# A change to a kernel

A Trainium2 kernel in Tile. Each change is traced through the code before it is run; then its result is given, and at the end why.

## The inputs

From the reference program:

~~~python
D_MODEL = 1024
BATCH = 1
SEQ = 256
DEPTH = 2
DEC_BATCH = 8
DEC_SEQ = 4
PAST_LEN = 2048
PAGE_SIZE = 128
N_MIXERS = 2
N_GDN_LAYERS = (DEPTH + 1) // 2
N_SSM_LAYERS = DEPTH // 2
CONV_WIDTH = 4
EPS = 1e-6
GDN_QK_HEADS = 8
GDN_V_HEADS = 16
GDN_HEAD_DIM = 128
GDN_QK_DIM = GDN_QK_HEADS * GDN_HEAD_DIM
GDN_V_DIM = GDN_V_HEADS * GDN_HEAD_DIM
GDN_CONV_DIM = 2 * GDN_QK_DIM + GDN_V_DIM
GDN_PROJ = GDN_CONV_DIM + GDN_V_DIM + 2 * GDN_V_HEADS
GDN_CHUNK = 64
SSM_D_INNER = 2 * D_MODEL
SSM_HEAD_DIM = 64
SSM_HEADS = SSM_D_INNER // SSM_HEAD_DIM
SSM_GROUPS = 4
SSM_STATE = 128
SSM_CONV_DIM = SSM_D_INNER + 2 * SSM_GROUPS * SSM_STATE
SSM_PROJ = SSM_D_INNER + SSM_CONV_DIM + SSM_HEADS
SSM_CHUNK = 64
FFN_HIDDEN = ((-(-8 * D_MODEL // 3) + 255) // 256) * 256
kernel_name = "hybrid_gdn_ssd_adaln_decode_step"
~~~

The reference program's inputs, by name, type and shape:

~~~text
x_prompt: float32 [1, 256, 1024]
x_sample: float32 [8, 4, 1024]
c_prompt: float32 [1, 1024]
c_sample: float32 [8, 1024]
state_gdn: float32 [1, 8, 16, 128, 128]
state_gdn_conv: float32 [1, 8, 3, 4096]
state_ssm: float32 [1, 8, 32, 64, 128]
state_ssm_conv: float32 [1, 8, 3, 3072]
w_mod: float32 [2, 1024, 6144]
b_mod: float32 [2, 6144]
norm_mix: float32 [2, 1024]
norm_ffn: float32 [2, 1024]
norm_final: float32 [1024]
gdn_w_in: float32 [1, 1024, 6176]
gdn_conv_w: float32 [1, 4, 4096]
gdn_a_log: float32 [1, 16]
gdn_dt_bias: float32 [1, 16]
gdn_norm: float32 [1, 128]
gdn_w_out: float32 [1, 2048, 1024]
ssm_w_in: float32 [1, 1024, 5152]
ssm_conv_w: float32 [1, 4, 3072]
ssm_conv_b: float32 [1, 3072]
ssm_a_log: float32 [1, 32]
ssm_dt_bias: float32 [1, 32]
ssm_d: float32 [1, 32]
ssm_norm: float32 [1, 2048]
ssm_w_out: float32 [1, 2048, 1024]
ffn_w_gate_up: float32 [2, 1024, 5632]
ffn_w_down: float32 [2, 2816, 1024]
~~~

## The kernel

This version passes the check below. Parts that the changes do not touch are left out, as marked.

~~~python
from contextlib import ExitStack, contextmanager
import concourse.bass as bass
import concourse.tile as tile
from concourse import mybir
from concourse._compat import with_exitstack
F32 = mybir.dt.float32
F32R = mybir.dt.float32r
I32 = mybir.dt.int32
AF = mybir.ActivationFunctionType
ALU = mybir.AluOpType
ADD, SUB, MUL, MIN, MAX = ALU.add, ALU.subtract, ALU.mult, ALU.min, ALU.max
P = 128
NP_ = 256
NS = 32
NT = NP_ + NS
NB = 8
DM = 1024
KD = DM // P
# ... lines 19 to 22 left out
def tile_hybrid_step(ctx: ExitStack, tc: tile.TileContext, I, O):
# ... lines 24 to 26 left out
    wp = ctx.enter_context(tc.tile_pool(name="wp", bufs=1))
    psd = ctx.enter_context(tc.tile_pool(name="psd", bufs=3, space=bass.MemoryType.PSUM))
    psm = ctx.enter_context(tc.tile_pool(name="psm", bufs=2, space=bass.MemoryType.PSUM))
    half = []
    pss = ctx.enter_context(tc.tile_pool(name="pss", bufs=1, space=bass.MemoryType.PSUM))
    dram = ctx.enter_context(tc.tile_pool(name="dram", bufs=1, space=bass.MemoryType.DRAM))
    def pm(shape, name, tag="f"):
        if tag == "m" and half:
            if len(half) == 1:
                half.append(psm.tile([P, 512], F32, tag="m", name=name))
                t = half[1][:, 0:256]
            else:
                t = half.pop()[:, 256:512]
# ... lines 40 to 50 left out
    def mm(out, lhsT, rhs, start=True, stop=True):
        return T.matmul(out, lhsT=lhsT, rhs=rhs, start=start, stop=stop)
    def burst(calls):
        first = calls[0]()
        with tc.issue_after(first.ins), tc.high_priority(offset=4000):
# ... lines 56 to 65 left out
            return S.activation(out=out, in_=a, func=f, bias=bias, scale=scale)
        else:
            return S.activation(out=out, in_=a, func=f, bias=bias, scale=scale, accum_out=accum)
    def cp(out, a):
        S.activation(out=out, in_=a, func=AF.Copy)
    ident = const.tile([P, P], F32, name="ident")
    ones = const.tile([P, P], F32, name="ones")
    triU = const.tile([P, P], F32, name="triU")
    mKQ = const.tile([P, 2, P], F32, name="mKQ")
    mS = const.tile([P, 2, P], F32, name="mS")
    lstS = const.tile([P, P], F32, name="lstS")
    strict32 = const.tile([P, 32], F32, name="strict32")
    eps = const.tile([P, 1], F32, name="eps")
    def sel(ap, pattern, base, cm, op=ALU.is_ge, fill=0.0):
        G.affine_select(out=ap, in_=ap, pattern=pattern, compare_op=op, fill=fill, base=base,
                        channel_multiplier=cm)
    G.memset(ident, 0.0)
    sel(ident, [[-1, P]], 0, 1, ALU.not_equal, 1.0)
    csT = const.tile([P, KD, 32], F32, name="csT")
    G.memset(csT, 0.0)
    G.memset(ones, 1.0)
    G.memset(eps, EPS)
    G.memset(triU, 1.0)
    sel(triU, [[1, P]], 0, -1)
    G.memset(mKQ, 1.0)
    sel(mKQ[:, 1, :], [[1, P]], 0, -1)
    sel(mKQ[:, 0, :].rearrange("p (b i) -> p b i", i=32), [[32, 4], [0, 32]], -1, -1)
    G.memset(mS, 1.0)
    G.memset(lstS, 1.0)
    for m, b0, c0, c1 in ((mS[:, 0, :], -1, 1, -1), (mS[:, 1, :], 0, 1, -1), (lstS[:, :], -1, -1, 1)):
        mv = m.rearrange("p (b t) -> p b t", t=4)
        sel(m, [[c0, P]], b0, c1)
        sel(mv, [[-4, 32], [0, 4]], 0, 1)
        sel(mv, [[4, 32], [0, 4]], 3, -1)
    lastS = const.tile([P, P], F32, name="lastS")
    G.memset(lastS, 1.0)
    sel(lastS, [[0, P]], -127, 1)
    G.memset(strict32, 1.0)
    for b in range(4):
        sel(strict32[32 * b:32 * b + 32], [[1, 32]], -1, -1)
    x = const.tile([P, KD, NT], F32, name="x")
    hh = const.tile([P, KD, NT], F32R, name="hh")
    hl = const.tile([P, KD, NT], F32R, name="hl")
    vT = [const.tile([P, P], F32, name=f"vT{i}") for i in range(4)]
    bmodT = vT[0][:, 0:96].rearrange("p (l s k) -> p l s k", l=2, s=6)
    nmix = lambda l: vT[0][:, 96 + 8 * l:104 + 8 * l]
    nffn = lambda l: vT[0][:, 112 + 8 * l:120 + 8 * l]
    nfin = vT[2][:, 120:128]
    cwg = vT[1].rearrange("p (w r) -> p w r", w=4)
    cws = vT[2][:, 0:120].rearrange("p (w r) -> p w r", w=5)
    nwssm = vT[3][:, 0:16]
    nwg = vT[3][:, 16:17]
    def raw_tile(name):
# ... lines 119 to 129 stand in the diff
                burst([lambda q=q, k=k, r=r_: mm(pmod[32 * q:32 * q + 32, :], csT[:, k, :], r[:, 256 * q:256 * q + 256],
# ... lines 131 to 137 stand in the diff
        pt = pm([P, 2, P], "pt")
        for h in range(2):
            T.transpose(pt[:, h, :], mt[:, h * P:(h + 1) * P], ident)
        tt(m.rearrange("p (q h) r -> p h q r", h=2),
           pt.rearrange("p h (q r) -> p h q r", q=4)[:, :, :, 0:9],
           bmodT[:, l, s, :].rearrange("p (q h) -> p h q", h=2).unsqueeze(3).to_broadcast([P, 2, 4, 9]), ADD)
        if s in (1, 4):
            nw = nmix(l) if s == 1 else nffn(l)
            stt(m, m, 1.0, nw.unsqueeze(2).to_broadcast([P, KD, 9]), ADD, MUL)
        yield
    mod = {(l, s): const.tile([P, KD, 9], F32, name=f"modT{l}{s}") for l in range(2) for s in range(6)}
    todo = []
    def queue_mods(l, ss_):
        for s in ss_:
            todo.append(mod_steps(l, s, mod[l, s]))
    done = [0]
    def fill(n=1):
        while n > 0 and todo:
            try:
                next(todo[0])
                n -= 1
                done[0] += 1
            except StopIteration:
                todo.pop(0)
    def ensure(rounds):
        fill(8 * rounds - done[0])
    neaS = const.tile([P, 32], F32, name="neaS")
    lnw = const.tile([P, 1], F32, name="lnw")
    class Norm:
        def add(self, k):
            if k == 0:
                self.acc = wp.tile([P, NT], F32, tag="acc", name="acc", bufs=1)
                act(self.acc, x[:, k, :], AF.Square)
                return
            sq = sqt("sq")
            act(sq, x[:, k, :], AF.Square)
            if k < KD - 1:
                tt(self.acc, self.acc, sq, ADD)
                if k == 3:
                    act(lnw, self.acc[:, 0:1], AF.Ln, bias=eps)
                return
            self.ss = pm([P, NT], "ss", "f" if half else "m")
            mm(self.ss, ones, self.acc, stop=False)
            self.mm = mm(self.ss, ones, sq, start=False)
        def rstd(self):
            r = wp.tile([P, NT], F32, tag="rs", name="rs", bufs=1)
            act(r, self.ss, AF.Ln, bias=eps, scale=1.0 / DM)
            act(r, r, AF.Exp, scale=-0.5)
            return r
        def apply(self, A, B, u=None, W=None, c0=0, at=()):
            r = None if u is not None else self.rstd()
            t = sqt("hs")[:, 0:256].rearrange("p (k t) -> p k t", k=KD)
            t4 = t.rearrange("p k (b t) -> p k b t", t=4)
            xs = (x if u is None else u)[:, :, NP_:NT].rearrange("p k (b t) -> p k b t", t=4)
            bc = lambda a: a[:, :, 1:9].unsqueeze(3).to_broadcast([P, KD, NB, 4])
            tt(t4, xs, bc(A), MUL)
            if u is None:
                tt(t, t, r[:, NP_:NT].unsqueeze(1).to_broadcast([P, KD, NS]), MUL)
            tt(t4, t4, bc(B), ADD)
            cp(hh[:, :, NP_:NT], t)
            tt(hl[:, :, NP_:NT], t, hh[:, :, NP_:NT].bitcast(F32), SUB)
            for k in range(KD):
                for i, a_ in enumerate(at):
                    if a_ == k:
                        load_early(W, c0, 4 * i, 4)
                if u is None:
                    v = sqt("hu")[:, 0:NP_]
                    stt(v, x[:, k, 0:NP_], A[:, k, 0:1], r[:, 0:NP_], MUL, MUL)
                    h = act(hh[:, k, 0:NP_], v, AF.Identity, bias=B[:, k, 0:1])
                    last = stt(hl[:, k, 0:NP_], v, B[:, k, 0:1], hh[:, k, 0:NP_].bitcast(F32), ADD, SUB)
                else:
                    v = u[:, k, 0:NP_]
                    ts(v, v, A[:, k, 0:1], B[:, k, 0:1], MUL, ADD)
                    cp(hh[:, k, 0:NP_], v)
                    tt(hl[:, k, 0:NP_], v, hh[:, k, 0:NP_].bitcast(F32), SUB)
            if u is None:
                self.after = [h, last]
        @contextmanager
        def behind(self):
            with tc.issue_after(self.after[0].ins), tc.issue_after(self.after[1].ins), \
                    tc.issue_after(self.mm.ins):
# ... lines 219 to 225 left out
    def chunk_load(W, c0, k0, nk, off=100):
        r = raw_tile("rw")
        n = nk * 256
        SY.dma_start(r[:, :n].rearrange("p (k c) -> p k c", c=256),
                     W[k0 * P:(k0 + nk) * P, c0:c0 + 256].rearrange("(k p) c -> p k c", p=P))
# ... lines 231 to 236 left out
    early = {}
    def load_early(W, c0, k0, nk):
        early[c0, k0] = chunk_load(W, c0, k0, nk, 0)
    def dense_chunk(ps, W, c0, k0, nk, kr, xh, xl):
        wh, wl = early.pop((c0, k0), None) or chunk_load(W, c0, k0, nk)
        for m in range(2):
            for k in range(nk):
                o = k * 256 + m * P
                kk = k0 + k
# ... lines 246 to 249 left out
    def dense_g(ps, W, c0, nK, xh, xl):
        ps.extend(psd.tile([P, NT], F32, tag="d", name="pd") for _ in range(2))
        for k0 in range(0, nK, 4):
            yield from dense_chunk(ps, W, c0, k0, min(4, nK - k0), (0, nK), xh, xl)
# ... lines 254 to 289 left out
    def mods(n):
        for _ in range(n):
            fill(1)
# ... lines 293 to 296 left out
    def plan(text, kinds):
        gens, n = [], 0
        for w in text.split():
            make, steps = kinds[w[0]]
            gens.append(make(int(w[1:])))
            n += steps or int(w[1:])
        return chain_gens(*gens), n
    def load32(W, c0):
        r = raw_tile("rw32")
        rv = r[:, :KD * 32].rearrange("p (k c) -> p k c", c=32)
        SY.dma_start(rv, W[:, c0:c0 + 32].rearrange("(k p) c -> p k c", p=P))
        wh = wp.tile([P, 1024], F32R, tag="wh", name="wh32", bufs=4)
        wl = wp.tile([P, 1024], F32R, tag="wl", name="wl32", bufs=2)
        G.memset(wh.bitcast(F32), 0.0)
        G.memset(wl.bitcast(F32), 0.0)
        whv = wh.rearrange("p (k c) -> p k c", c=P)
        wlv = wl.rearrange("p (k c) -> p k c", c=P)
        cp(whv[:, :, 0:32], rv)
        tt(wlv[:, :, 0:32], rv, whv[:, :, 0:32].bitcast(F32), SUB)
        return whv, wlv
    def dense32(W, c0, xh, xl):
        ps = psd.tile([P, NT], F32, tag="d", name="pd")
        whv, wlv = early.pop((c0, 32), None) or load32(W, c0)
        for k in range(KD):
            mm(ps, whv[:, k, :], xh[:, k, :], start=(k == 0), stop=False)
            mm(ps, wlv[:, k, :], xh[:, k, :], start=False, stop=False)
            mm(ps, whv[:, k, :], xl[:, k, :], start=False, stop=(k == KD - 1))
# ... lines 324 to 431 left out
    def out_proj(W, parts, nK, xh, xl, gt, nrm):
        for k0s in parts:
            ks = range(k0s[0], k0s[1], 4)
            wide = 2 if k0s[1] < nK and len(parts) == 2 and k0s[1] == 12 else 1
            for p0 in range(0, 4, wide):
# ... lines 437 to 440 left out
                for k0 in ks:
                    for p_ in pairs:
                        for m, _ in enumerate(dense_chunk(ps[p_], W, 256 * p_, k0, min(4, k0s[1] - k0), k0s, xh, xl)):
                            if k0 == ks[-1]:
                                with tc.high_priority(offset=100 if nrm is final[0] else 0):
                                    residual(2 * p_ + m, ps[p_][m], gt)
                                if k0s[1] == nK:
                                    nrm.add(2 * p_ + m)
                            yield
    def gdn(gt1, nrm):
        W = I["gdn_w_in"][0]
        gst = ExitStack()
        half.append(0)
        gp = gst.enter_context(tc.tile_pool(name="gp", bufs=1))
        sp = gst.enter_context(tc.tile_pool(name="gsp", bufs=2))
# ... lines 456 to 459 left out
        S.dma_start(dtb, I["gdn_dt_bias"][0].partition_broadcast(P))
        S.dma_start(nea, I["gdn_a_log"][0].partition_broadcast(P))
        S.dma_start(neaS, I["ssm_a_log"][0].partition_broadcast(P))
# ... lines 463 to 562 left out
        cv = Conv(sp, cwg, I["state_gdn_conv"][0], 32, O[3][0, 0], O[7][0], False)
# ... lines 564 to 566 left out
        def z_pair(j):
            r, q = j // 4, j % 4
            ps = []
            yield from dense_g(ps, W, 4096 + j * 256, KD, hh, hl)
# ... lines 571 to 575 left out
        def q_pair(p_):
            ps = []
            yield from dense_g(ps, W, p_ * 256, KD, hh, hl)
# ... lines 579 to 589 left out
        def v_pair(j):
            r, q = j // 4, j % 4
            ps = []
            yield from dense_g(ps, W, 2048 + j * 256, KD, hh, hl)
            vf = []
            for e in range(2):
                vf.append(sp.tile([P, 256], F32, tag="kf", name="vf"))
# ... lines 597 to 605 left out
        def s0_products(r, km):
# ... lines 607 to 614 left out
            for b in range(NB):
                s0 = raw_tile("s0")
                SY.dma_start(s0.rearrange("p (h v) -> p h v", h=8),
                             I["state_gdn"][0, b, 8 * r:8 * r + 8].rearrange("h k v -> k h v"))
# ... lines 619 to 624 left out
        with tc.tile_pool(name="gp1", bufs=1) as p1:
# ... lines 626 to 636 left out
            with tc.issue_after(eD.ins):
# ... lines 638 to 641 left out
            def k_pair(p_):
                ps = []
                yield from dense_g(ps, W, 1024 + p_ * 256, KD, hh, hl)
                kf = []
                for m in range(2):
                    j = 2 * p_ + m
                    kf.append(sp.tile([P, 256], F32, tag="kf", name="kf"))
# ... lines 649 to 660 left out
            w1, n1 = plan("k0 q0 k1 k3 q1 k2 q2 q3", dict(k=(k_pair, 7), q=(q_pair, 5), z=(z_pair, 5), v=(v_pair, 7)))
# ... lines 662 to 782 left out
        def scan(j):
            vt, zs = vts.pop(j), zss.pop(j)
            PP, U, Kd = pres.pop(j)
# ... lines 786 to 889 left out
            tt(epA[:, r], t2, p, SUB)
            po = apply_n([cb[:, e, :] for e in range(2)], epA[:, r])
            yield
            tt(qo, po, qo, ADD)
            oss = p2.tile([P, 2], F32, tag="soss", name="soss")
            for e in range(2):
                act(junk, qo[:, e, :], AF.Square, accum=oss[:, e:e + 1])
            ts(oss, oss, rq2[:, 16 + r:17 + r], 1.0 / P, MUL, MUL)
            ts(oss, oss, EPS, None, ADD)
            rr = p2.tile([P, 2], F32, tag="srr", name="srr")
            newton_rsqrt(p2, rr, oss, 2, "n2")
            ts(rr, rr, rq[:, 16 + r:17 + r], None, MUL)
            pO = pm([P, 2, P], "spO")
            for e in range(2):
                ts(qo[:, e, :], qo[:, e, :], rr[:, e:e + 1], None, MUL)
                T.transpose(pO[:, e, :], qo[:, e, :], ident)
            yield
            zv = zsm[:, r].rearrange("p e q t -> p (e q t)")
            stt(zv, pO.rearrange("p e t -> p (e t)"), nwg, zv, MUL, MUL)
            yield
        def sample_out(r, qs):
            for q in qs:
                oh, ol = ogt[4 * r + q]
                og = zsm[:, r, :, q, :]
                cp(oh[:, :, NP_:NT], og)
                tt(ol[:, :, NP_:NT], og, oh[:, :, NP_:NT].bitcast(F32), SUB)
            yield
        def seq(*g):
            return chain_gens(*g)
        class OV:
            def __init__(self, i):
                self.i = i
            def __getitem__(self, k):
                return ogt[k[1] // 2][self.i][:, k[1] % 2, :]
        proj = out_proj(I["gdn_w_out"][0], ((0, 8), (8, 16)), 16, OV(0), OV(1), gt1, nrm)
        run = lambda g: [None for _ in g]
        run(pre(0))
        fk = dict(v=(v_pair, 7), z=(z_pair, 5), m=(mods, 0), s=(sample, 9), p=(lambda n: take(proj, n), 0),
                  o=(lambda n: sample_out(n // 100, range(n // 10 % 10, n % 10)), 1))
        for j, (line, more) in enumerate((
                ("v2 m4 v3", 3),
                ("v4 m1 m3 z4", 6),
                ("m4 s0 v5", -2),
                ("m2 z5 v6", -1),
                ("v7 z6 m1 o004", 1),
                ("z7 p4 m1 s1", 0),
                ("m4 p5", 3),
                ("p1 o102 m3 p6 m1 o123", -1))):
            fl, n = plan(line, fk)
            weave((scan(j), 14), (pre(j + 1) if j < 7 else None, 13), (fl, n + more))
        run(sample_out(1, range(3, 4)))
        ensure(3)
# ... lines 942 to 947 stand in the diff
        ah = fp.tile([P, KF, NT], F32R, name="ah")
        al = fp.tile([P, KF, NT], F32R, name="al")
        W, WD = I["ffn_w_gate_up"][l], I["ffn_w_down"][l]
        def main():
            for p_ in range(KF // 2):
                pg, pu, gs = [], [], []
                yield from dense_g(pg, W, p_ * 256, KD, hh, hl)
                for m in range(2):
                    t = fp.tile([P, NT], F32, tag="gs", name="gs", bufs=4)
                    act(t, pg[m], AF.Silu)
                    gs.append(t)
                yield from dense_g(pu, W, FFN + p_ * 256, KD, hh, hl)
                for m in range(2):
                    k = 2 * p_ + m
                    t = gs[m]
                    tt(t, t, pu[m], MUL)
                    cp(ah[:, k, :], t)
                    tt(al[:, k, :], t, ah[:, k, :].bitcast(F32), SUB)
            yield from out_proj(WD, ((0, KF),), KF, ah, al, gt2, nrm)
        work = late(fst)
        with prev.behind():
            next(work)
# ... lines 970 to 975 stand in the diff
    def pattern(lp, src, outs, coefs, n, nm, vw=None):
        t = late_tile(lp, nm)
        h_ = t[:, 0:n]
        cp(h_, src)
        vw = vw or (lambda a: a)
        for i, (o, (c_, m_)) in enumerate(zip(outs, coefs)):
# ... lines 982 to 989 stand in the diff
            sel(selB[:, q, :].rearrange("p (b s t) -> p b s t", s=4, t=4), [[-4, NB], [0, 4], [-1, 4]], -32 * q, 1,
                ALU.not_equal, 1.0)
        kB = late_tile(lp, "kB").bitcast(F32).rearrange("p (j x) -> p j x", j=8)
        for r in range(2):
            G.tensor_copy(kB[:, 4 * r:4 * r + 4, :].rearrange("p j (b s t) -> p (j b) s t", s=4, t=4),
                          kqs[:, r, 0].rearrange("p q (b t) -> p (q b) t", t=4).unsqueeze(2).to_broadcast([P, 32, 4, 4]))
        KB = [lp.tile([P, 8 * P], F32R, name=f"KB{v}") for v in range(2)]
        for h2 in range(2):
            pk = pm([P, 4, P], "lk")
            for i in range(4):
                T.transpose(pk[:, i, :], kB[:, 4 * h2 + i, :], ident)
            pattern(lp, pk.rearrange("p a b -> p (a b)"), [KB[v][:, 512 * h2:512 * h2 + 512] for v in range(2)],
                    [(cK[:, v:v + 1], mK[:, v:v + 1]) for v in range(2)], 512, "lk")
        ddA = late_tile(lp, "ddA")[:, 0:512].bitcast(F32).rearrange("p (i x) -> p i x", i=4)
        for i in range(4):
            ts(ddA[:, i, :], epA[:, i // 2, i % 2, :], bteA[:, i:i + 1], None, MUL)
        DB = lp.tile([P, 2, 4, 256], F32R, name="DB")
        for q in range(4):
            pd = pm([P, 512], "ld")
            mm(pd, selB[:, q, :], ddA.rearrange("p a b -> p (a b)"))
            pattern(lp, pd, [DB[:, :, q, :]], [(cD, pat[:, 1:2])], 512, "ld",
                    lambda a: a.rearrange("p (r y) -> p r y", r=2))
        yield
        for b in range(NB):
            bq, v = b // 2, b % 2
            s = slice(32 * bq, 32 * bq + 32)
            for r in range(2):
                s0 = late_tile(lp, "s0u").bitcast(F32)
                s0v = s0.rearrange("p (h v) -> p h v", h=8)
                SY.dma_start(s0v, I["state_gdn"][0, b, 8 * r:8 * r + 8].rearrange("h k v -> k h v"))
                for q2 in range(2):
                    pu = pm([P, 4, P], "lu")
                    for i in range(2):
                        q = 2 * q2 + i
                        mm(pu[:, 2 * i:2 * i + 2, :].rearrange("p e v -> p (e v)"),
                           KB[v][s, (4 * r + q) * P:(4 * r + q + 1) * P], DB[s, r, q, :])
                    for i in range(4):
                        h = 4 * q2 + i
                        stt(s0v[:, h, :], s0v[:, h, :], elS[:, 2 * r + h % 2, h // 2, b:b + 1], pu[:, i, :], MUL, ADD)
                    yield
                SY.dma_start(O[6][0, b, 8 * r:8 * r + 8].rearrange("h k v -> k h v"), s0v)
    def ssm(gt1, nrm):
        W = I["ssm_w_in"][0]
        gst = ExitStack()
        gp = gst.enter_context(tc.tile_pool(name="sp0", bufs=1))
        yh = gp.tile([P, 16, NT], F32R, name="yh")
        yl = gp.tile([P, 16, NT], F32R, name="yl")
        dtb = gp.tile([P, 32], F32, name="sdtb")
        SY.dma_start(dtb, I["ssm_dt_bias"][0].partition_broadcast(P))
        Dp = gp.tile([P, 16], F32, name="Dp")
        Dr = gp.tile([P, 32], F32, name="Dr")
        SY.dma_start(Dr, I["ssm_d"][0].partition_broadcast(P))
# ... lines 1042 to 1056 left out
        sp = gst.enter_context(tc.tile_pool(name="sp1", bufs=2))
# ... lines 1058 to 1060 left out
        f2 = lambda a: a.rearrange("p a b -> p (a b)")
        f3 = lambda a: a.rearrange("p a b c -> p (a b c)")
        def decays():
            pdt = dense32(W, 5120, hh, hl)
            room = [sp.tile([P, 2, 384], F32, tag="sD", name="dec", bufs=3).rearrange("p e t -> p (e t)")
                    for _ in range(2)]
# ... lines 1067 to 1069 left out
                def tile(shape, dtype=F32, tag=None, name=None):
                    i = 0 if at_[0] + shape[1] <= 768 else 1
                    o = at_[i]
                    at_[i] += shape[1]
                    return room[i][0:shape[0], o:o + shape[1]]
# ... lines 1075 to 1085 left out
            softplus(Carve, f2(dt), 128, "ss")
# ... lines 1087 to 1121 left out
            mm(f2(plast), lastS, f2(cum))
# ... lines 1123 to 1139 left out
        cv = Conv(sp, cws, I["state_ssm_conv"][0], 24, O[5][0, 0], O[9][0], True)
        def bc_pair(p_):
            ps = []
            yield from dense_g(ps, W, 4096 + p_ * 256, KD, hh, hl)
# ... lines 1144 to 1156 left out
        def x_pair(g, h2):
            if h2 == 0:
                xfs[g] = sp.tile([P, 4, NP_], F32, tag="xf", name="xf")
                xts[g] = sp.tile([P, 2, 4, P], F32, tag="xt", name="xt")
            xf, xt = xfs[g], xts[g]
            ps = []
            yield from dense_g(ps, W, 2048 + (4 * g + 2 * h2) * P, KD, hh, hl)
            for m in range(2):
                pp = 2 * h2 + m
                at = cv.block(ps[m], 4 * g + pp)
                cv.silu(at, xf[:, pp, :], xsA[:, pp, g, :])
                yield
            px = pm([P, 2, 2, P], "pxt")
            for m in range(2):
                for c in range(2):
                    T.transpose(px[:, c, m, :], xf[:, 2 * h2 + m, c * P:(c + 1) * P], ident)
            hs_ = 8 * g + 4 * h2
            for c in range(2):
                tt(xt[:, c, 2 * h2:2 * h2 + 2, :].rearrange("p k (e y) -> p (k e) y", e=2),
# ... lines 1176 to 1178 left out
        def z_pair(g, h2):
            ps = []
            yield from dense_g(ps, W, (4 * g + 2 * h2) * P, KD, hh, hl)
# ... lines 1182 to 1188 left out
                D = sp.tile([P, 2, 384], F32, tag="sD", name="D", bufs=3)
# ... lines 1190 to 1199 left out
        def core(g, pt="m"):
            xf, xt = xfs.pop(g), xts.pop(g)
            CBm = epA.rearrange("p r e t -> p (r e) t")[:, 0:3, :]
            pcb = pm([P, 3, P], "pcb", pt)
            mm(f2(pcb[:, 0:2, :]), BC[:, g, 0:P], BC[:, 4 + g, :])
# ... lines 1205 to 1208 left out
            for pp in range(4):
                D = Ds.pop((g, pp))
                tt(D, D, f2(CBm).unsqueeze(1).to_broadcast([P, 2, 384]), MUL)
                py = pm([P, NP_], "py", pt)
                for e in range(2):
                    s = slice(64 * e, 64 * e + 64)
                    mm(py[s, :], xt[:, 0, pp, s], D[:, e, 0:256], stop=False)
                for e in range(2):
                    s = slice(64 * e, 64 * e + 64)
                    mm(py[s, P:], xt[:, 1, pp, s], D[:, e, 256:384], start=False)
                yield
                blk = 4 * g + pp
                stt(xf[:, pp, :], xf[:, pp, :], Dp[:, blk:blk + 1], py, MUL, ADD)
                tt(xf[:, pp, :], xf[:, pp, :], zfs[g, pp // 2][:, pp % 2, :], MUL)
                if pp == 0:
                    sq = sp.tile([P, NP_], F32, tag="sqa", name="sqa", bufs=1)
                    act(sq, xf[:, pp, :], AF.Square)
                else:
                    s1 = sqt("ssq")[:, 0:NP_]
                    act(s1, xf[:, pp, :], AF.Square)
# ... lines 1229 to 1233 left out
            xv = xt.rearrange("p c k (e y) -> p c (k e) y", e=2)
# ... lines 1235 to 1238 left out
            for pp in range(4):
                for c in range(2):
                    mm(pst[:, pp, :], xt[:, c, pp, :], Bt[:, c, g, :], start=(c == 0), stop=(c == 1))
# ... lines 1242 to 1245 left out
            for pp in range(4):
                blk = 4 * g + pp
                stt(xf[:, pp, :], xf[:, pp, :], nwssm[:, blk:blk + 1], r, MUL, MUL)
                cp(yh[:, blk, 0:NP_], xf[:, pp, :])
                tt(yl[:, blk, 0:NP_], xf[:, pp, :], yh[:, blk, 0:NP_].bitcast(F32), SUB)
                yield
        pyo = []
        def s0_products():
            kms = sp.tile([P, 1024], F32, tag="skms", name="skms", bufs=1)
            G.memset(kms, 0.0)
            masked_blocks(kms, BCs[:, 1])
            pyo.append(pss.tile([P, 512], F32, tag="s", name="pyo"))
            for b in range(NB):
                hs = []
                for h2 in range(2):
                    h0 = raw_tile("h0")
                    SY.dma_start(h0.rearrange("p (k n) -> p k n", k=8),
                                 I["state_ssm"][0, b, 16 * h2:16 * h2 + 16].rearrange("(k e) p n -> (e p) k n", e=2))
                    for gi in range(2):
# ... lines 1265 to 1269 left out
                        cp(h0[:, s], f2(pt))
                        hs.append(h0[:, s])
# ... lines 1272 to 1277 left out
        def sample_decays():
            cbs = sp.tile([P, 1024], F32, tag="skms", name="scbs", bufs=1).rearrange("p (i t) -> p i t", i=8)
            scb_.append(cbs)
            SY.dma_start(cbs, cumsd[:].partition_broadcast(P))
            yield
            for i in range(8):
                ts(cbs[:, i, :], cbs[:, i, :], cumA[:, i:i + 1], 0.0, SUB, MIN)
            act(cbs, cbs, AF.Exp)
            yield
        def sample():
            cbs = scb_[0]
            pcb = pm([P, P], "apcb")
            mm(pcb, f2(BCs[:, 0]), f2(BCs[:, 1]))
            CBA = sp.tile([P, P], F32, tag="CBA", name="CBA", bufs=1)
            tt(CBA, pcb, mS[:, 1, :], MUL)
            for i in range(8):
                stt(cbs[:, i, :], cbs[:, i, :], dtA[:, i:i + 1], CBA, MUL, MUL)
            pxa = pm([P, 4, P], "pxa")
            for pp in range(4):
                T.transpose(pxa[:, pp, :], f2(xsA[:, pp]), ident)
            xtA = sp.tile([P, 512], F32, tag="hT", name="xtA")
            cp(xtA, f2(pxa))
            yield
            py = pm([P, 512], "apy")
            for i in range(8):
                mm(py[:, 64 * i:64 * i + 64], cbs[:, i, :], xtA[:, 64 * i:64 * i + 64])
            yield
            yA = sp.tile([P, 512], F32, tag="hT", name="yA")
            tt(yA.rearrange("p (h y) -> p h y", h=8), pyo[0].rearrange("p (h y) -> p h y", h=8),
               ecA.unsqueeze(2).to_broadcast([P, 8, 64]), MUL)
            tt(yA, yA, py, ADD)
            pyT = pm([P, 4, P], "pyT")
            for pp in range(4):
                T.transpose(pyT[:, pp, :], yA[:, pp * P:(pp + 1) * P], ident)
            yield
            y1 = sp.tile([P, 4, 4, NS], F32, tag="so", name="y1s", bufs=1)
            tt(y1, xsA, kg(Dp), MUL)
            tt(f3(y1), f3(y1), f2(pyT), ADD)
            yield
            tt(f3(y1), f3(y1), f3(zsA), MUL)
            sq = sp.tile([P, 4, P], F32, tag="hT", name="sqs")
            act(f2(sq), f3(y1), AF.Square)
            pn = pm([P, 512], "apn")
            for pp in range(4):
                mm(pn[:, 0:1], sq[:, pp, :], ones[:, 0:1], start=(pp == 0), stop=(pp == 3))
            yield
            r = group_rstd(pn, 1)
            tt(y1, y1, kg(nwssm), MUL)
            y1k = y1.rearrange("p k g t -> p k (g t)")
            tt(y1k, y1k, r.unsqueeze(1).to_broadcast([P, 4, P]), MUL)
            yv = lambda a: a[:, :, NP_:NT].rearrange("p (g k) t -> p k g t", k=4)
            cp(yv(yh), y1)
            tt(yv(yl), y1, yv(yh).bitcast(F32), SUB)
# ... lines 1331 to 1337 stand in the diff
        kinds = dict(x=(lambda n: x_pair(n // 10, n % 10), 7), z=(lambda n: z_pair(n // 10, n % 10), 5), m=(mods, 0),
                     s=(lambda n: take(s0, n), 0), D=(lambda n: sample_decays(), 2), S=(lambda n: take(smp_, n), 0),
# ... lines 1340 to 1346 stand in the diff
                ("p24", 0, "m8", 12, 15, 0, "f"))):
            main, n = plan(line, kinds)
            side, m = plan(side, kinds)
            weave((core(g - 1, tag) if g else None, nc_), (main, n + more),
                  (prep(g) if g < 4 else None, np_), (side if m else None, m + smore))
# ... lines 1352 to 1357 stand in the diff
        bB = late_tile(lp, "bB")[:, 0:512].bitcast(F32).rearrange("p (j x) -> p j x", j=4)
        G.tensor_copy(bB.rearrange("p j (b s t) -> p (j b) s t", s=4, t=4),
                      BCs[:, 0].rearrange("p q (b t) -> p (q b) t", t=4).unsqueeze(2).to_broadcast([P, 32, 4, 4]))
        pk = pm([P, 4, P], "lb")
        for i in range(4):
            T.transpose(pk[:, i, :], bB[:, i, :], ident)
        BB = lp.tile([P, 4, 2, P], F32R, name="BB")
        pattern(lp, pk.rearrange("p a b -> p (a b)"), [BB[:, :, v, :] for v in range(2)],
                [(cK[:, v:v + 1], mK[:, v:v + 1]) for v in range(2)], 512, "lb",
                lambda a: a.rearrange("p (g n) -> p g n", g=4))
        XB = lp.tile([P, 4, 512], F32R, name="XB")
        for g in range(4):
            xt_ = late_tile(lp, "xB").bitcast(F32)
            xB = xt_[:, 0:512].rearrange("p (k x) -> p k x", k=4)
            for s_ in range(4):
                G.tensor_copy(xB.rearrange("p k (b s t) -> p k b s t", s=4, t=4)[:, :, :, s_, :],
                              xsA[:, :, g, :].rearrange("p k (b t) -> p k b t", t=4))
            px = pm([P, 8, 64], "lx")
            for k in range(4):
                T.transpose(px[:, 2 * k:2 * k + 2, :].rearrange("p a b -> p (a b)"), xB[:, k, :], ident)
            xw = xt_[:, 512:1024].rearrange("p (k y) -> p k y", k=8)
            tt(xw, px, dtwB[:, 8 * g:8 * g + 8].unsqueeze(2).to_broadcast([P, 8, 64]), MUL)
            pattern(lp, xw.rearrange("p a b -> p (a b)"), [XB[:, g, :]], [(cD, pat[:, 1:2])], 512, "lx")
        yield
        for bq in range(4):
            for h2 in range(2):
                hv, Bz = [], []
                for g in (2 * h2, 2 * h2 + 1):
                    t = lp.tile([P, 2 * P], F32R, tag="Bz", name="Bz", bufs=3)
                    act(t, BB[:, g].rearrange("p v n -> p (v n)").bitcast(F32), AF.Copy, scale=mB[:, bq:bq + 1])
                    Bz.append(t)
                for v in range(2):
                    t = late_tile(lp, "h0u").bitcast(F32).rearrange("p (k n) -> p k n", k=8)
                    SY.dma_start(t, I["state_ssm"][0, 2 * bq + v, 16 * h2:16 * h2 + 16].rearrange(
                        "(k e) p n -> (e p) k n", e=2))
                    hv.append(t)
                for k2 in range(4):
                    pu = pm([P, 2, 2, P], "lsu")
                    for i in range(2):
                        k = 2 * k2 + i
                        g, pp = 2 * h2 + k // 4, k % 4
                        mm(pu[:, i].rearrange("p v n -> p (v n)"), XB[:, g, pp * P:(pp + 1) * P], Bz[k // 4])
                    for i in range(2):
                        k = 2 * k2 + i
                        g, pp = 2 * h2 + k // 4, k % 4
                        for v in range(2):
                            o = 8 * g + 2 * bq + v
                            stt(hv[v][:, k, :], hv[v][:, k, :], elP[:, pp, o:o + 1], pu[:, i, v, :], MUL, ADD)
                    yield
                for v in range(2):
                    SY.dma_start(O[8][0, 2 * bq + v, 16 * h2:16 * h2 + 16].rearrange("(k e) p n -> (e p) k n", e=2), hv[v])
    queue_mods(0, (1, 0, 2, 3, 4, 5))
    queue_mods(1, range(6))
    nrm = Norm()
    with tc.tile_pool(name="boot", bufs=1) as bp:
        cin = bp.tile([9, DM], F32, name="cin")
        SY.dma_start(cin[0:1], I["c_prompt"])
        SY.dma_start(cin[1:9], I["c_sample"])
        act(cin, cin, AF.Silu)
        pc = pm([P, KD, 32], "pc")
        for k in range(KD):
            T.transpose(pc[:, k, 0:9], cin[:, k * P:(k + 1) * P], ident[:9, :9])
        cp(csT[:, :, 0:9], pc[:, :, 0:9])
        fill(2)
        vr = [bp.tile([P, P], F32, name=f"vr{i}") for i in range(4)]
        rw = lambda a: a.rearrange("(r c) -> r c", c=P)
        SY.dma_start(vr[0][0:96], I["b_mod"].rearrange("l (r c) -> (l r) c", c=P))
        SY.dma_start(vr[0][96:112], I["norm_mix"].rearrange("l (r c) -> (l r) c", c=P))
        SY.dma_start(vr[0][112:128], I["norm_ffn"].rearrange("l (r c) -> (l r) c", c=P))
        for i, n in enumerate((P, P, NS)):
            t = bp.tile([P, DM], F32, name=f"xt{i}")
            src = I["x_prompt"][0, i * P:(i + 1) * P, :] if i < 2 else I["x_sample"].rearrange("b t d -> (b t) d")
# ... lines 1430 to 1435 left out
            if i < 2:
                fill(2)
# ... lines 1438 to 1440 left out
        fill(4)
        for k in range(KD):
            nrm.add(k)
        r = nrm.rstd()
        xr = bp.tile([P, KD, NT], F32, name="xr")
        for k in range(KD):
            tt(xr[:, k, :], x[:, k, :], r, MUL)
        SY.dma_start(vr[1], I["gdn_conv_w"].rearrange("o w (r c) -> (o w r) c", c=P))
        SY.dma_start(vr[2][0:96], I["ssm_conv_w"].rearrange("o w (r c) -> (o w r) c", c=P))
        SY.dma_start(vr[2][96:120], I["ssm_conv_b"].rearrange("o (r c) -> (o r) c", c=P))
        SY.dma_start(vr[2][120:128], rw(I["norm_final"]))
        SY.dma_start(vr[3][0:16], I["ssm_norm"].rearrange("o (r c) -> (o r) c", c=P))
        SY.dma_start(vr[3][16:17], I["gdn_norm"])
        pv = pm([P, 4, P], "pv2")
        for i, n in ((1, P), (2, P), (3, 17)):
            T.transpose(pv[:, i, :n], vr[i][:n], ident[:n, :n])
            V.tensor_copy(vT[i][:, :n], pv[:, i, :n])
        for t in (vT[1], vT[2][:, 0:120], vT[3][:, 0:17]):
            ts(t, t, 0.5, None, MUL)
        ensure(2)
        early[6144, 32] = load32(I["gdn_w_in"][0], 6144)
        nrm.apply(mod[0, 1], mod[0, 0], xr, I["gdn_w_in"][0], 1024, ())
    gt1, sh2, sc2, gt2 = [mod[0, s] for s in (2, 3, 4, 5)]
    nrm = Norm()
    gdn(gt1, nrm)
    half.clear()
    nrm.apply(sc2, sh2, None, I["ffn_w_gate_up"][0], 0, (0,))
    c2 = ctx.enter_context(tc.tile_pool(name="const2", bufs=1))
    mB = c2.tile([P, 4], F32, name="mB")
    G.memset(mB, 0.0)
    for bq in range(4):
        G.memset(mB[32 * bq:32 * bq + 32, bq:bq + 1], 1.0)
    pat = c2.tile([P, 3], F32, name="pat")
    cK = c2.tile([P, 2], F32, name="cK")
    mK = c2.tile([P, 2], F32, name="mK")
    cD = c2.tile([P, 1], F32, name="cD")
    with tc.tile_pool(name="boot2", bufs=1) as bp:
        pr = bp.tile([P, 3, P], F32, name="pr")
        G.memset(pr, 0.0)
        for i, w in enumerate((8, 4, 16)):
            G.memset(pr[:, i, :].rearrange("p (a h w) -> p a h w", h=2, w=w)[:, :, 1, :], 1.0)
        pp_ = pm([P, 3, P], "ppat")
        for i in range(3):
            T.transpose(pp_[:, i, :], pr[:, i, :], ident)
        V.tensor_copy(pat, pp_[:, :, 0])
        mD = pat[:, 1:2]
        ts(cD, mD, -2.0, 1.0, MUL, ADD)
        pv2 = bp.tile([P, 2], F32, name="pv2")
        ts(pv2[:, 0:1], pat[:, 2:3], -1.0, 1.0, MUL, ADD)
        V.tensor_copy(pv2[:, 1:2], pat[:, 2:3])
        cl = bp.tile([P, 1], F32, name="cl")
        ts(cl, pat[:, 0:1], -2.0, 1.0, MUL, ADD)
        ts(cK, pv2, cl, None, MUL)
        ts(mK, pv2, pat[:, 0:1], None, MUL)
    xsA = c2.tile([P, 4, 4, NS], F32, name="xsA")
    dtwB = c2.tile([P, 32], F32, name="dtwB")
    elP = c2.tile([P, 4, 32], F32, name="elP")
    BCs = c2.tile([P, 2, 4, NS], F32, name="BCs")
    mods1 = [mod[1, s] for s in range(6)]
# ... lines 1500 to 1511 stand in the diff
            self.w = fin.tile([P, DM], F32, name="nfb")
            SY.dma_start(self.w, I["norm_final"].partition_broadcast(P))
            self.y = [fin.tile([P, DM], F32, name=f"y{i}") for i in range(3)]
            self.ss = fin.tile([P, 3, 6], F32, name="fss")
            G.memset(self.ss, 1.0)
            G.memset(self.ss[:, :, 5], EPS)
        def add(self, k):
            if k % 2 == 0 and k < 6:
                return
            k0, c = (k - 1, k // 2) if k < 6 else (k, k - 3)
            w = (k + 1 - k0) * P
            for i, n in enumerate((P, P, NS)):
                p_ = pm([P, 256], "fa", "m" if i == 2 else "f")
                for m in range(k + 1 - k0):
                    T.transpose(p_[:n, m * P:(m + 1) * P], x[:, k0 + m, i * P:i * P + n], ident)
                act(sqt("fjunk")[:n, 0:w], p_[:n, 0:w], AF.Square, scale=DM ** -0.5, accum=self.ss[:n, i, c:c + 1])
                tt(self.y[i][:n, k0 * P:k0 * P + w], p_[:n, 0:w], self.w[:n, k0 * P:k0 * P + w], MUL)
        def finish(self):
            a = fin.tile([P, 3], F32, name="fa")
            r = fin.tile([P, 3], F32, name="fr")
            V.tensor_reduce(out=a, in_=self.ss, op=ADD, axis=mybir.AxisListType.X)
            newton_rsqrt(fin, r, a, 3, "nf")
            for i, n in enumerate((P, P, NS)):
                dst = O[0][0, i * P:(i + 1) * P, :] if i < 2 else O[1].rearrange("b t d -> (b t) d")
                for h, s in enumerate((slice(0, 512), slice(512, DM)) if i < 2 else (slice(0, DM),)):
                    y = self.y[i][:n, s]
                    if h == 1:
                        act(y, y, AF.Copy, scale=r[:n, i:i + 1])
                    else:
                        ts(y, y, r[:n, i:i + 1], None, MUL)
# ... lines 1542 to 1548 stand in the diff
        'gdn_norm', 'gdn_w_out', 'ssm_w_in', 'ssm_conv_w', 'ssm_conv_b', 'ssm_a_log', 'ssm_dt_bias', 'ssm_d',
        'ssm_norm', 'ssm_w_out', 'ffn_w_gate_up', 'ffn_w_down']
_OUTS = [(1, 256, 1024), (8, 4, 1024), (1, 1, 16, 128, 128), (1, 1, 3, 4096), (1, 1, 32, 64, 128), (1, 1, 3, 3072),
         (1, 8, 16, 128, 128), (1, 8, 3, 4096), (1, 8, 32, 64, 128), (1, 8, 3, 3072)]
def kernel(**inputs):
    import numpy as _np
    import concourse.bacc as _bacc
    import concourse.tile as _tile
    from concourse import mybir as _mybir
    from concourse.bass_utils import run_bass_kernel_spmd as _run
    nc = _bacc.Bacc("TRN2", target_bir_lowering=False, num_devices=1)
    arrays, I, O = {}, {}, []
    for name in _INS:
        a = _np.ascontiguousarray(inputs[name])
        arrays[f"in_{name}_dram"] = a
        I[name] = nc.dram_tensor(f"in_{name}_dram", a.shape, _mybir.dt.from_np(a.dtype), kind="ExternalInput").ap()
    for i, shape in enumerate(_OUTS):
        O.append(nc.dram_tensor(f"out_{i}_dram", shape, _mybir.dt.float32, kind="ExternalOutput").ap())
    with _tile.TileContext(nc) as tc:
        tile_hybrid_step(tc, I, O)
    r = _run(nc, [arrays], core_ids=[0])
    return tuple(r.results[0][f"out_{i}_dram"] for i in range(len(_OUTS)))
~~~

## The check

Each version is built for the chip and then run in the instruction-level simulator with its race detector on. The run must end, and the outputs must be finite and agree with the reference within bounds. A version can fail by a data race, a semaphore race, a deadlock, NaN or inf, wrong values, a read of memory that it has not written, or a refusal by the build. The simulator fills memory that was never written with NaN and refuses most reads of bytes that still belong to an earlier tile. Tile gives a tile its slot at its first write; tiles of one tag take their slots in the order in which the code first writes them, while other ready work may be reordered; a deadlock over slots is found when the kernel is built.

## Change 1, to the kernel above

~~~diff
--- before.py
+++ after.py
@@ -119,11 +119,12 @@
         return wp.tile([P, 1024], F32, tag="raw", name=name, bufs=6)
     def sqt(name):
         return wp.tile([P, NT], F32, tag="sq", name=name, bufs=3)
+    spare = []
     def mod_steps(l, s, m):
         pmod = pss.tile([P, 256], F32, tag="s", name=f"mod{l}{s}")
         rs_ = []
         for k in range(KD):
-            r = raw_tile(f"wm{l}{s}{k}")
+            r = spare.pop(0)() if spare else raw_tile(f"wm{l}{s}{k}")
             SY.dma_start(r, I["w_mod"][l, k * P:(k + 1) * P, s * DM:(s + 1) * DM])
             rs_.append(r)
             if k % 2:
@@ -131,7 +132,7 @@
                                                  start=(k == 1), stop=(k == KD - 2))
                        for k, r_ in ((k, rs_[1]), (k - 1, rs_[0])) for q in range(4)])
                 rs_.clear()
-            if k < KD - 1:
+            if k:
                 yield
         mt = sqt("mt")[:, 0:256]
         cp(mt, pmod)
@@ -942,6 +943,11 @@
         run(proj)
         ensure(6)
         gst.close()
+    def hold(nrm, tiles):
+        spare.extend(tiles)
+        fill(3)
+        with tc.issue_after(nrm.mm.ins):
+            fill(4)
     def ffn(l, gt2, prev, nrm, late, n_late, n_mods):
         fst = ExitStack()
         fp = fst.enter_context(tc.tile_pool(name=f"ffn{l}", bufs=1))
@@ -970,6 +976,11 @@
         fill(n_mods[0])
         n_mods[1] = n_mods[1] if l == 0 else 96 - done[0]
         weave((main(), 136), (work, n_late), (mods(n_mods[1]), n_mods[1] + n_mods[2]) if n_mods[1] > 0 else (None, 0))
+        if l == 0:
+            ensure(8)
+            early[5120, 32] = load32(I["ssm_w_in"][0], 5120)
+            load_early(I["ssm_w_in"][0], 4096, 0, 4)
+            hold(nrm, [lambda: late_tile(lps[0], "wms").bitcast(F32)] * 4)
         fst.close()
     def late_tile(lp, name):
         return lp.tile([P, 1024], F32R, tag="st", name=name, bufs=4)
@@ -982,8 +993,10 @@
             u = (late_tile(lp, nm + "u")[:, 0:n] if i else t[:, n:2 * n]).bitcast(F32)
             act(u, src, AF.Copy, scale=m_)
             stt(o, vw(h_.bitcast(F32)), c_, vw(u), MUL, ADD)
+    lps = []
     def late_gdn(fst):
         lp = fst.enter_context(tc.tile_pool(name="lateg", bufs=1))
+        lps.append(lp)
         selB = lp.tile([P, 4, P], F32, name="selB")
         G.memset(selB, 0.0)
         for q in range(4):
@@ -1331,7 +1344,7 @@
             yield
         s0 = s0_products()
         seq = chain_gens
-        fill(4)
+        fill(1)
         weave((decays(), 6), (seq(*[bc_pair(p_) for p_ in range(4)]), 29), (mods(4), 18))
         smp_ = sample()
         proj = out_proj(I["ssm_w_out"][0], ((0, 12), (12, 16)), 16, yh, yl, gt1, nrm)
@@ -1340,7 +1353,7 @@
                      p=(lambda n: take(proj, n), 0),
                      Z=(lambda n: mix(z_pair(n // 100, n // 10 % 10), 5, take(smp_, n % 10), n % 10), 9))
         for g, (line, more, side, smore, nc_, np_, tag) in enumerate((
-                ("z01 z00 x00 x01", 3, "m8", 8, 0, 8, "m"),
+                ("z01 z00 x00 x01", 3, "m4", 8, 0, 8, "m"),
                 ("z11 x10 x11 z10", 5, "s28", 2, 13, 23, "f"),
                 ("x20 x21 z21 z20", 0, "s13 D2", 4, 16, 7, "m"),
                 ("x30 x31 Z304 z31 S9", 0, "", 0, 17, 9, "m"),
@@ -1352,6 +1365,11 @@
         for _ in proj:
             pass
         ensure(11)
+        for k0 in (0, 4):
+            load_early(I["ffn_w_gate_up"][1], 0, k0, 4)
+        flat = lambda t: t.rearrange("p a b c -> p (a b c)")
+        hold(nrm, [lambda: f2(sp.tile([P, 4, NP_], F32, tag="xf", name="wmx"))] * 2 +
+             [lambda: flat(sp.tile([P, 2, 4, P], F32, tag="xt", name="wmt"))] * 2)
         gst.close()
     def late_ssm(fst):
         lp = fst.enter_context(tc.tile_pool(name="lates", bufs=1))
@@ -1500,12 +1518,10 @@
     prev, nrm = nrm, Norm()
     ffn(0, gt2, prev, nrm, late_gdn, 36, [6, 10, 9])
     sh1, sc1, gt1, sh2, sc2, gt2 = mods1
-    ensure(8)
-    early[5120, 32] = load32(I["ssm_w_in"][0], 5120)
-    nrm.apply(sc1, sh1, None, I["ssm_w_in"][0], 4096, (0,))
+    nrm.apply(sc1, sh1)
     nrm = Norm()
     ssm(gt1, nrm)
-    nrm.apply(sc2, sh2, None, I["ffn_w_gate_up"][1], 0, (4,))
+    nrm.apply(sc2, sh2)
     fin = ctx.enter_context(tc.tile_pool(name="fin", bufs=1))
     class Final:
         def __init__(self):
@@ -1542,7 +1558,7 @@
                     SY.dma_start(dst[:, s], y)
     prev, nrm = nrm, Final()
     final[0] = nrm
-    ffn(1, gt2, prev, nrm, late_ssm, 36, [6, 0, 9])
+    ffn(1, gt2, prev, nrm, late_ssm, 36, [0, 0, 9])
     nrm.finish()
 _INS = ['x_prompt', 'x_sample', 'c_prompt', 'c_sample', 'state_gdn', 'state_gdn_conv', 'state_ssm', 'state_ssm_conv',
         'w_mod', 'b_mod', 'norm_mix', 'norm_ffn', 'norm_final', 'gdn_w_in', 'gdn_conv_w', 'gdn_a_log', 'gdn_dt_bias',
~~~

### Trace

1. The hunks in order.
 - `mod_steps`: a tile source `spare` is added. The skipped yield moves from k = 7 to k = 0. It touches wp tag "raw" and PSUM tag "s".
 - `hold`: new. It runs 3 mod steps, then 4 steps behind `nrm.mm`.
 - `ffn`, l == 0: `ensure(8)`, `load32`, `load_early` and `hold` on four tag "st" tiles now come before `fst.close()`.
 - `lps`: records lateg's pool.
 - `ssm`: `fill(4)` becomes `fill(1)`, and "m8" becomes "m4" for g = 0. Its end gains two early loads and a `hold` on xf and xt tiles.
 - Both layer-1 `apply` calls lose their load arguments. ffn 1 gets `[0, 0, 9]`.

2. Does a round still take eight steps? The old yields came after k = 0..6 plus the last one, which is 8. The new `if k:` yields after k = 1..7 plus the last one, which is also 8. The first step now loads k = 0 and 1 and bursts. Step 2 loads k = 2, step 3 loads k = 3 and bursts, and step 7 loads k = 7 and bursts. Step 8 copies, transposes and writes `m`. `fill(8 * rounds - done[0])` therefore still ends a round at each multiple of 8.

3. `hold` is run by hand with `done` = 64. `fill(3)` first meets StopIteration from round 8, pops it without counting, and starts round 9.
 - Step 1 pops two spares (k = 0, 1), and its burst reads both.
 - Step 2 pops the third. Step 3 pops the fourth, and its burst reads k = 3 and k = 2.
 - `spare` is now empty, and each of the four tiles has its DMA write and all four q-readers traced.

 `fill(4)` then covers k = 4..7 on `raw_tile`, and `done` is 71. So no spare tile is accessed after the `fst.close()` or `gst.close()` that follows.

4. Counts onward.
 - gdn ends with `ensure(6)` = 48. ffn 0 adds 6 and 10, making 64, so `ensure(8)` adds nothing. Hold gives 71.
 - In ssm, `fill(1)` gives 72, `mods(4)` 76 and "m4" 80. Formerly it was 68, 72, 80, so the state at g = 1 is equal.
 - The last "m8" gives 88 and `ensure(11)` adds nothing. Hold gives 95.
 - In ffn 1, `fill(0)` then `96 - done[0]` = 1 completes round 12.

 Each consumer has its modulation in time. Layer 1's `apply(sc1, sh1)` needs rounds 7 and 8. ssm's gt1 is round 9, finished by `fill(1)`. `apply(sc2, sh2)` needs 10 and 11. ffn 1's gt2 is round 12, finished early in the weave, whereas its residuals come only after all of `KF // 2` pairs.

5. PSUM tag "s" has one slot, and pmod now stays open across `apply`. Does another "s" tile get in between? The printed other user is `pyo.append(pss.tile([P, 512], F32, tag="s", ...))` in `s0_products`, first stepped by "s28" in g = 1, at `done` = 80, a round boundary. It is read by `sample`, whose last steps are "S9" in g = 3, ahead of the "m8" round. At the ssm end the slot is again between rounds. pmod's first write also moves from a round's second step to its first, which matters only for an "s" tile written exactly one step into a round. No printed line does that. gdn's "s" allocation is left out.

6. Open accumulation: does `first_mm` of something else clear pmod's bits while it is open? Clearing reaches one 2 KiB bank per quadrant written, by the Trainium skill's PSUM page. Live tiles do not share a bank, and `half` packing concerns tag "m" only. pmod has its bank alone, and its own start flags are still on k = 1.

7. `issue_after(nrm.mm.ins)`: is `mm` set, and can a cycle form? `add` sets it at k = 7. In ffn 0 that occurs in `out_proj` inside `main()`, and in ssm in the exhausted `for _ in proj: pass`. `nrm.mm` needs residuals of modulations from rounds 6 and 9, both complete, and nothing from round 9's or 12's tail respectively. The added edges go from later matmuls back to it, so they point one way.

8. Slots for the spares. Tag "st" has `bufs=4`, and four wms tiles take the four slots once the s0u stores have read them. Those stores are traced within the weave before `hold`. The weave's body is left out, but a generator with 33 yields against 36 is meant to end there. sp has `bufs=2`, so two xf and two xt fit. The last xf readers are `core(3)`'s `cp` and `tt`, and xt's are the pst matmuls, all traced before `hold`. None of those readers waits on a wm tile.

9. Shapes. late_tile is `[P, 1024]`. xf is 4 x 256 and xt is 2 x 4 x 128, each flattened to 1024. The DMA source is 128 x 1024 and the reads are 256q:256q+256. The bitcast DMA into an F32R tile follows the form of s0u, and the matmul sees F32 on both operands. `f2`, `sp`, `late_tile` and `lps` are all bound before the call.

10. Early keys. (5120, 32) and (4096, 0) are inserted after ffn 0's weave. ffn's up-projection at p_ = 5 also has c0 = 2816 + 1280 = 4096, so could it steal one? It ran already within `main()`, so the first taker is ssm's `bc_pair(0)`. (0, 0) and (0, 4) are inserted after ssm's `z_pair(0, 0)` and its out_proj, which also use c0 = 0. The first taker is ffn 1's gate pair 0, at k0 = 0 and then 4. No stale weight is taken.

11. Do tags "wh" (4) and "wl" (2) lock up? Before ssm one load32 and one chunk hold two wl. At the ssm end two chunks hold two wl, if chunk_load takes one each (its allocation is left out). The next load is traced only after an earlier one's matmuls, which need only hh and hl. `apply` writes those without any wl. Raw use is 2 + 4 at most, equal to 6, and the two are freed by conversion.

12. Removed work: `apply` with `at=()` skips `load_early`, so `W=None` is never indexed. `self.after` is still set, as `u` is None, so `behind` in ffn 1 works. No pool gains a tag or a larger tile, so space is unchanged.

13. No fault was found. The riskiest new access is the DMA into xf and xt slots just before `gst.close()`. It is closed by the burst at k = 3 within `fill(3)`, which traces the last readers before the close. What remains is the left-out weave and the left-out "s" user in gdn. The forecast is a pass.

Verdict before the run: it passes the check (chance of passing: 85 in 100).

### Result

The version passed the check. It also gave the right result on a Trainium2 chip.

## Why change 1 passed

A near version deadlocked:

~~~text
DeadlockException: Deadlock detected!
Tile scbs_10245 (needed by I-10246, InstDMACopy from kernel.py::1294) is waiting for a slot of tag 'skms' of pool 'sp1' (bufs=1); all of that tag's slots are held by skms_9184.
Tile rw_9480 (needed by I-9481, InstDMACopy from kernel.py::230) is waiting for a slot of tag 'raw' of pool 'wp' (bufs=6); all of that tag's slots are held by h0_9189, h0_9245, h0_9318, h0_9374, h0_9446, wm144_8961.
Tile pyo_9188 (needed by I-9289, InstMatmult from kernel.py::52) is waiting for a slot of tag 's' of pool 'pss' (bufs=1); all of that tag's slots are held by mod14_8858.
[cut]
~~~

From that version to this one:

~~~diff
--- before.py
+++ after.py
@@ -1354,9 +1354,9 @@
                      Z=(lambda n: mix(z_pair(n // 100, n // 10 % 10), 5, take(smp_, n % 10), n % 10), 9))
         for g, (line, more, side, smore, nc_, np_, tag) in enumerate((
-                ("z01 z00 x00 x01", 3, "m8", 8, 0, 8, "m"),
+                ("z01 z00 x00 x01", 3, "m4", 8, 0, 8, "m"),
                 ("z11 x10 x11 z10", 5, "s28", 2, 13, 23, "f"),
                 ("x20 x21 z21 z20", 0, "s13 D2", 4, 16, 7, "m"),
                 ("x30 x31 Z304 z31 S9", 0, "", 0, 17, 9, "m"),
-                ("p24", 0, "m4", 12, 15, 0, "f"))):
+                ("p24", 0, "m8", 12, 15, 0, "f"))):
             main, n = plan(line, kinds)
             side, m = plan(side, kinds)
~~~

The place most easily broken is PSUM tag "s" of `pss`, with `bufs=1`, shared by `pmod` and `pyo`.

In this version `done` is 71 after `hold`, 72 after `fill(1)`, 76 after `mods(4)` and 80 after "m4" at g = 0. Since 80 is a multiple of 8, round 10 is finished and no `pmod` is open when "s28" at g = 1 first reaches `pyo`. The "m8" at g = 4 then runs round 11 whole, after the "S9" at g = 3.

The near version has "m8" at g = 0, so `done` is 84: round 11, `mod14`, stands four steps in, with k = 4 loaded. The message shows this: "s" is held by `mod14_8858`, and "raw" holds `wm144_8961`, whose burst comes only with k = 5. The four remaining steps stand in "m4" at g = 4, later in the code. `pyo_9188` waits for `mod14`; likely the five `h0` tiles wait for the `pyo` matmuls, `rw_9480` for them, and `mod14`'s last loads stand behind in tag "raw". `scbs_10245` waits for `skms_9184`, the `kms` of `s0_products`.

The rule, that tiles of one tag get slots in code order and a slot is freed only after its last access, is Tile's; the message confirms the holders.

The trace in hindsight. Steps 4 and 5 decided it: 71, 72, 76, 80, then `pyo` "at `done` = 80, a round boundary". That is the condition which the near version broke. Step 13 ranked the DMA into the xf and xt slots as the riskiest access; the near run points instead to the "s" slot, already closed in step 5.

Left-out lines carried the end of the late generator inside `weave` (step 8, "meant to end there"), the allocation in `chunk_load` (step 11) and gdn's "s" user (step 5). The pass settles that none of these deadlocks or races in the build and simulator, and the chip run gave the right result.

To carry over. When a change shifts how generator steps are split between phases, recount the running total at each point where another tile of a one-slot tag is first written, and check that the earlier holder's last access is already traced there, or that it does not wait for the new tile or for work behind it.
